# A change to a kernel

A Trainium2 kernel in raw Bass for eight cores. Each change is traced through the code before it is run; then its result is given, and at the end why.

## The inputs

From the reference program:

~~~python
D_MODEL = 1024
BATCH = 1
SEQ = 256
DEPTH = 1
MIX_WIDTH = D_MODEL
ATT_HEADS = 8
ATT_HEAD_DIM = 64
IDX_HEADS = 8
IDX_DIM = 64
TOPK_MAX = 256
RET_HEADS = 4
RET_QK_DIM = 128
RET_V_DIM = 128
ROPE_THETA = 10000.0
Q_BLOCK = 128
RET_CHUNK = 128
PEER_HEADS = 8
PEER_NKEYS = 128
PEER_KEY_DIM = 256
PEER_HALF = PEER_KEY_DIM // 2
PEER_TOPK = 16
N_EXPERTS = PEER_NKEYS * PEER_NKEYS
N_MOD = 6
EPS = 1e-6
IN_SPLITS = (ATT_HEADS * ATT_HEAD_DIM, ATT_HEADS * ATT_HEAD_DIM, ATT_HEADS * ATT_HEAD_DIM,
             IDX_HEADS * IDX_DIM, IDX_DIM, IDX_HEADS,
             RET_HEADS * RET_QK_DIM, RET_HEADS * RET_QK_DIM, RET_HEADS * RET_V_DIM, RET_HEADS * RET_V_DIM)
IN_COLS = (3 * ATT_HEADS * ATT_HEAD_DIM + IDX_HEADS * IDX_DIM + IDX_DIM + IDX_HEADS
           + 2 * RET_HEADS * RET_QK_DIM + 2 * RET_HEADS * RET_V_DIM)
kernel_name = "hymba_dsa_retnet_peer_adaln"
_drawn_inputs = setup_inputs
def setup_inputs(seed: int = 0) -> dict:
    key = jax.random.key(seed)
    ks = jax.random.split(key, 13)
    f = jnp.float32
    d = D_MODEL
    nrm = jax.random.normal
    return {
        "x": nrm(ks[0], (BATCH, SEQ, d), f),
        "c": nrm(ks[1], (BATCH, d), f),
        "w_ada": nrm(ks[2], (DEPTH, d, N_MOD * d), f) * (0.5 * d ** -0.5),
        "b_ada": 0.01 * nrm(ks[3], (DEPTH, N_MOD * d), f),
        "norm_mix_g": 1.0 + 0.01 * nrm(ks[4], (DEPTH, d), f),
        "w_in": nrm(ks[5], (DEPTH, d, IN_COLS), f) * d ** -0.5,
        "w_out": nrm(ks[6], (DEPTH, MIX_WIDTH, d), f) * MIX_WIDTH ** -0.5,
        "norm_ffn_g": 1.0 + 0.01 * nrm(ks[7], (DEPTH, d), f),
        "w_pq": nrm(ks[8], (DEPTH, d, PEER_HEADS * PEER_KEY_DIM), f) * d ** -0.5,
        "sub_keys": nrm(ks[9], (DEPTH, PEER_HEADS, 2, PEER_NKEYS, PEER_HALF), f) * PEER_HALF ** -0.5,
        "u_emb": nrm(ks[10], (DEPTH, N_EXPERTS, d), f) * d ** -0.5,
        "v_emb": nrm(ks[11], (DEPTH, N_EXPERTS, d), f) * PEER_HEADS ** -0.5,
        "norm_final_g": 1.0 + 0.01 * nrm(ks[12], (d,), f),
    }
def setup_inputs(seed=0):
    import zlib
    import numpy as np
    out = dict(_drawn_inputs(seed))
    spreads = {}
    factors = {'b_ada': 4.701, 'norm_mix_g': 8.0, 'norm_ffn_g': 26.604, 'norm_final_g': 33.309}
    for name, (base, spread) in spreads.items():
        noise = np.random.default_rng([zlib.crc32(name.encode()), seed]).standard_normal(out[name].shape)
        drawn = base * np.exp(spread * noise) if base else spread * noise
        out[name] = __import__('jax').numpy.asarray(drawn.astype(out[name].dtype))
    for name, factor in factors.items():
        out[name] = (out[name] * factor).astype(out[name].dtype)
    return out
~~~

## The kernel

This version passes the check below. Parts that the changes do not touch are left out, as marked.

~~~python
from contextlib import ExitStack
import numpy as np
import concourse.bass as bass
from concourse import mybir
F32 = mybir.dt.float32
U32 = mybir.dt.uint32
ALU = mybir.AluOpType
ACT = mybir.ActivationFunctionType
AX_X = mybir.AxisListType.X
CORES = 8
P = 128
D = 1024
KC = D // P
T = 256
TC = T // P
TO = T // CORES
TE = T + TO
G = P // TO
DQ = D // G
ATT_H, ATT_D = 8, 64
RET_H, RET_D = 4, 128
TOPK = min(256, T // 4)
PEER_H, NKEYS, PTOP = 8, 128, 16
QUADS = PEER_H // G
N_EXPERTS = NKEYS * NKEYS
N_MOD = 6
SH_M, SC_M, GT_M, SH_F, SC_F, GT_F = range(N_MOD)
EPS = 1e-6
NEG = -1.0e30
TAKEN = -3.0e38
UNIT = 2048
RING = 14
LHS_RING = 4
W_IN = ("qi", "ka", "qa", "va", "kr", "qr", "vr", "gr")
ROW_MODS = (GT_M, SC_F, SH_F)
STREAM = (("mod", SC_M), ("mod", SH_M), ("in", "qi"), ("in", "ka"), ("modT", GT_M), ("in", "qa"), ("in", "va"),
          ("in", "kr"), ("modT", SC_F), ("in", "qr"), ("in", "vr"), ("modT", SH_F), ("in", "gr"), ("out", 0), ("pq", 0),
          ("pq", 1), ("mod", GT_F))
UNITS_OF = {"mod": 4, "modT": 4, "in": 2, "out": 4, "pq": 4}
FIRST_UNIT = {}
USER = []
for _part in STREAM:
    FIRST_UNIT[_part] = len(USER)
    for _ in range(UNITS_OF[_part[0]]):
        _pe = _part[0] != "modT"
        USER.append((_pe, sum(u[0] == _pe for u in USER) + 1))
N_UNITS = len(USER)
PE_UNITS = sum(u[0] for u in USER)
N_GATHERS = QUADS * PTOP
N_SPLIT = 4
N_WHOLE = N_GATHERS - N_SPLIT
EIDS_AT = (0, PTOP // 2, PTOP)
FFN_GAIN_ROW = N_MOD * G
FIN_GAIN_ROW = FFN_GAIN_ROW + G
N_ROWS = FIN_GAIN_ROW + G
OWN = dict(c=(0, 8), half=(8, 10), quarter=(10, 14), row=(14, 15), token_of=(15, 16), token=(16, 17), decay=(17, 18),
           row_of_chunk=(18, 20))
OWN_W = 20
TAB = dict(att=(0, 128), ret=(128, 384))
TAB_W = 384
OWN_TAB = dict(att=(0, 64), ret=(64, 192))
KIWI = ATT_D + ATT_H
def build(nc, own_in, xT, stream, keys_in, rows_in, cols_in, kiwi_in, tables, experts, out):
    with ExitStack() as ctx:
        def sb(name, *dims, dt=F32):
            return ctx.enter_context(nc.sbuf_tensor(name, [P, *dims], dt))
        def sem(name):
            return ctx.enter_context(nc.semaphore(name))
        ring = [sb(f"ring{s}", UNIT) for s in range(RING)]
        h = sb("h", KC, TE)
        own = sb("own", OWN_W)
# ... lines 72 to 90 left out
        top = [0]
        def part(*dims, again=False):
            if again:
                top[0] = 0
            n = int(np.prod(dims))
            at = top[0]
            top[0] += n
            assert top[0] <= shared_w, top[0]
            v = shared[:, at:at + n]
            if len(dims) == 2:
                v = v.rearrange("p (a b) -> p a b", a=dims[0])
            return v
        squares = part(KC, TE)
        rot_key = part(TC, 512, again=True)
        rot_a, rot_b = part(512), part(512)
        kaT, krT = part(4, T), part(4, T)
        va, vr = part(TC, 512), part(TC, 512)
        h_spread = part(D, again=True)
        u_prod = part(D)
        qry, qryT, score = part(QUADS, 2 * P), part(QUADS, 2 * P), part(QUADS * 2, NKEYS)
        cand = [part(PTOP * PTOP) for _ in range(QUADS)]
        hit = [part(2 * PTOP * PTOP) for _ in range(QUADS)]
        ki_raw, ki2, kiT = sb("ki_raw", P), sb("ki2", TC, P), sb("kiT", T)
        q_rot = {w: sb(f"{w}_rot", P) for w in ("qi", "qa", "qr")}
        q_diag = {w: sb(f"{w}_diag", G, 2, TO) for w in ("qi", "qa")}
        qrT = sb("qrT", P)
        wi = sb("wi", QUADS)
        relu = sb("relu", QUADS, T)
        isc, mask = sb("isc", T), sb("mask", T)
        best = sb("best", 8)
        prob, probT = sb("prob", QUADS, T), sb("probT", QUADS, TC, P)
        row_max, row_sum = sb("row_max", QUADS), sb("row_sum", QUADS)
        mixT = sb("mixT", KC, TO)
        inner, innerT = sb("inner", T), sb("innerT", TC, P)
        gate, centred, ret, sq_junk = sb("gate", P), sb("centred", P), sb("ret", P), sb("sq_junk", P)
        g_mean, g_var = sb("g_mean", 1), sb("g_var", 1)
        x1, hf, hfT, wide_junk = sb("x1", DQ), sb("hf", DQ), sb("hfT", 2, P), sb("wide_junk", DQ)
        ss, rs = sb("ss", 1), sb("rs", 1)
        val = sb("val", QUADS * 2, PTOP)
        idx, idx_f = sb("idx", QUADS * 2, PTOP, dt=U32), sb("idx_f", QUADS * 2, PTOP)
        cval, cpos, cpos_8 = sb("cval", QUADS, PTOP), sb("cpos", QUADS, PTOP, dt=U32), sb("cpos_8", 8, dt=U32)
        rank, rank_f = sb("rank", QUADS * 2, PTOP, dt=U32), sb("rank_f", QUADS * 2, PTOP)
        pick_key = sb("pick_key", QUADS * 2, PTOP)
        eid = sb("eid", N_GATHERS, dt=U32)
        half_id = sb("half_id", 2, N_SPLIT, dt=U32)
        low, pick_gate, gate_sum = sb("low", QUADS), sb("pick_gate", QUADS, PTOP), sb("gate_sum", QUADS)
        dots, gelus = sb("dots", N_GATHERS), sb("gelus", N_GATHERS)
        lhs = [sb(f"lhs{i}", TO) for i in range(LHS_RING)]
        keys = h[:].rearrange("p k t -> p (k t)")[:, 0:2 * PEER_H * NKEYS].rearrange("p (a n) -> p a n", n=NKEYS)
        ps = ctx.enter_context(nc.psum_tensor("ps", [P, 8, 512], F32))
        def owned(name):
            return own[:, OWN[name][0]:OWN[name][1]]
        def tb(name):
            return tab[:, TAB[name][0]:TAB[name][1]]
        def own_tb(name):
            return own_tab[:, OWN_TAB[name][0]:OWN_TAB[name][1]]
        iota = key_at[:, 0:PTOP]
        def unit(n):
            return ring[n % RING]
        def made(part):
            return units_used, USER[FIRST_UNIT[part] + UNITS_OF[part[0]] - 1][1]
        def used(n):
            pe, count = USER[n] if n < N_UNITS else (True, PE_UNITS + n - N_UNITS + 1)
            return units_used if pe else mod_units_used, count
        MEAN, GAINS, C_ROW, X_OWN, OWN_ROWS = 7, 2, (0, 1), 3, 0
        MOD = {SC_M: 6, SH_M: 5, GT_M: 0, SC_F: 1, SH_F: 3, GT_F: 4}
        MODT = {SC_M: 3, SH_M: 4}
        KI_RAW, WI, KI, KIT = 7, 6, 4, 4
        Q = {"qi": 5, "qa": 6, "qr": 6}
        QT = {"qi": 3, "qa": 6, "qr": 6}
        KEYS = (0, 1)
        KT = {"ka": (4, 3), "kr": (5, 4)}
        VALUES = (2, 7)
        INDEX, ISC, LOGITS, PROBT, ATT = 7, 5, 5, 4, 3
        INNER, INNERT, GR, RET, RETT = 3, 4, 5, 6, 4
        MIXED, SUMS, HFT, QRYT, SCORE = 5, 6, 4, 7, 3
        QRY = (2, 6)
        SPREAD, EXPERTS = (0, 1), 5
# ... lines 169 to 175 left out
        keys_loaded = sem("keys_loaded")
        slot_loaded = [sem(f"slot_loaded{s}") for s in range(RING)]
        gathered = [sem(f"gathered{s}") for s in range(RING)]
        u_gathered = [sem(f"u_gathered{i}") for i in range(N_SPLIT)]
        v_gathered = [sem(f"v_gathered{i}") for i in range(N_SPLIT)]
        units_used, mod_units_used = sem("units_used"), sem("mod_units_used")
        v_chain, s_chain = sem("v_chain"), sem("s_chain")
# ... lines 183 to 196 left out
        k_rotated = {w: sem(f"{w}_rotated") for w in ("ka", "kr")}
        kT_ready = {w: sem(f"{w}T_ready") for w in ("ka", "kr")}
        kT_copied = {w: sem(f"{w}T_copied") for w in ("ka", "kr")}
        v_copied = {w: sem(f"{w}_copied") for w in ("va", "vr")}
        index_ready, relu_ready, isc_ready = sem("index_ready"), sem("relu_ready"), sem("isc_ready")
        logits_ready, shifted, exp_ready = sem("logits_ready"), sem("shifted"), sem("exp_ready")
        prob_ready, probT_ready, probT_copied = sem("prob_ready"), sem("probT_ready"), sem("probT_copied")
        att_ready, att_copied = sem("att_ready"), sem("att_copied")
        inner_ready, inner_decayed, innerT_ready, innerT_copied = (
            sem("inner_ready"), sem("inner_decayed"), sem("innerT_ready"), sem("innerT_copied"))
        gr_exp, ret_raw, g_eps, g_root = sem("gr_exp"), sem("ret_raw"), sem("g_eps"), sem("g_root")
        ret_ready, retT_ready, retT_copied = sem("ret_ready"), sem("retT_ready"), sem("retT_copied")
        x1_squares, x1_sums, x1_eps, x1_root = sem("x1_squares"), sem("x1_sums"), sem("x1_eps"), sem("x1_root")
        hf_ready, hfT_ready, hfT_copied = sem("hf_ready"), sem("hfT_ready"), sem("hfT_copied")
        qry_copied, qryT_ready, qryT_copied, score_copied = (sem("qry_copied"), sem("qryT_ready"), sem("qryT_copied"),
                                                             sem("score_copied"))
        scored = sem("scored")
        spread_ready, spread_copied = sem("spread_ready"), sem("spread_copied")
        eid_ready, gate_low, gate_exp = sem("eid_ready"), sem("gate_low"), sem("gate_exp")
        dot_ready, gelu_ready, lhs_ready = sem("dot_ready"), sem("gelu_ready"), sem("lhs_ready")
        x2_squares, x2_sums, x2_eps, x2_root = sem("x2_squares"), sem("x2_sums"), sem("x2_eps"), sem("x2_root")
        out_ready, stored = sem("out_ready"), sem("stored")
        def u_loaded(e, j):
            if j < N_WHOLE:
                e.wait_ge(gathered[j % RING], 16 * (j // RING + 1))
            else:
                e.wait_ge(u_gathered[j - N_WHOLE], 16)
        def v_loaded(e, j):
            if j < N_WHOLE:
                e.wait_ge(gathered[j % RING], 16 * (j // RING + 1))
            else:
                e.wait_ge(v_gathered[j - N_WHOLE], 16)
        half_rows = experts.rearrange("e (z d) -> (e z) d", z=2)
        block = ctx.enter_context(nc.Block())
        @block.sync
        def _(sp):
            sp.dma_start(own[:], own_in).then_inc(own_loaded, 16)
            for n in range(N_UNITS):
                if n >= RING:
                    sp.wait_ge(*used(n - RING))
                if n == FIRST_UNIT["in", "qi"]:
                    sp.dma_start(tab[:], tables).then_inc(tab_loaded, 16)
                sp.dma_start(unit(n)[:], stream[n]).then_inc(slot_loaded[n % RING], 16)
            sp.wait_ge(out_ready, 1)
            sp.dma_start(out, wide_junk[:]).then_inc(stored, 16)
            sp.wait_ge(stored, 16)
        @block.gpsimd
        def _(pool):
            pool.iota(key_at[:], [[1, T]], base=0, channel_multiplier=0, allow_small_or_imprecise_dtypes=True
                      ).then_inc(counted, 1)
            pool.iota(token_at[:], [[0, G], [1, TO]], base=0, channel_multiplier=0, allow_small_or_imprecise_dtypes=True
                      ).then_inc(counted, 1)
            pool.memset(rows[:], 0.0).then_inc(rows_cleared, 1)
            pool.dma_start(in_cols[:], cols_in).then_inc(cols_loaded, 16)
            pool.wait_ge(rows_cleared, 1)
            pool.dma_start(rows[0:N_ROWS, :], rows_in).then_inc(rows_loaded, 16)
            pool.dma_start(kiwi[:], kiwi_in).then_inc(kiwi_loaded, 16)
            for j in range(N_GATHERS):
                n = N_UNITS + j
                if j in EIDS_AT:
                    pool.wait_ge(eid_ready, EIDS_AT.index(j) + 1)
                pool.wait_ge(*used(n - RING))
                if j < N_WHOLE:
                    pool.indirect_dma_start(out=unit(n)[:], out_offset=None, in_=experts,
                                            in_offset=bass.IndirectOffsetOnAxis(ap=eid[:, j:j + 1], axis=0)
                                            ).then_inc(gathered[j % RING], 16)
                else:
                    i = j - N_WHOLE
                    pool.indirect_dma_start(out=unit(n)[:, 0:D], out_offset=None, in_=half_rows,
                                            in_offset=bass.IndirectOffsetOnAxis(ap=half_id[:, 0, i:i + 1], axis=0)
                                            ).then_inc(u_gathered[i], 16)
            for i in range(N_SPLIT):
                pool.indirect_dma_start(out=unit(N_UNITS + N_WHOLE + i)[:, D:2 * D], out_offset=None, in_=half_rows,
                                        in_offset=bass.IndirectOffsetOnAxis(ap=half_id[:, 1, i:i + 1], axis=0)
                                        ).then_inc(v_gathered[i], 16)
        @block.scalar
        def _(e):
            def copy(to, source, done):
                e.activation(to, source, ACT.Copy).then_inc(done, 1)
            e.dma_start(h[:], xT).then_inc(x_loaded, 16)
            e.wait_ge(own_loaded, 16)
            e.activation(c_tmp[:], owned("c"), ACT.Exp, scale=-1.0).then_inc(c_exp, 1)
            e.wait_ge(distance_ready, 1)
            e.activation(decay[:], distance[:], ACT.Exp, scale=owned("decay")).then_inc(decay_exp, 1)
            e.wait_ge(c_spread, 1)
            copy(c_row[:], ps[:, C_ROW[0]:C_ROW[0] + 2, :].rearrange("p a n -> p (a n)"), c_row_copied)
            e.wait_ge(x_loaded, 16)
            for i in range(2):
                half = slice(i * KC // 2, (i + 1) * KC // 2)
                e.activation(squares[:, half, :], h[:, half, :], ACT.Square).then_inc(squared, 1)
            e.wait_ge(x_own_ready, 1)
            copy(x_own[:], ps[:, X_OWN, 0:DQ], x_own_copied)
            e.wait_ge(mean_eps, 1)
            e.activation(rstd[:], rstd[:], ACT.Sqrt).then_inc(root_ready, 1)
            e.wait_ge(gains_ready, 1)
            copy(gains[:], ps[:, GAINS, :].rearrange("p (a n) -> p a n", a=2), gains_copied)
            for i, m in enumerate((SC_M, SH_M)):
                e.wait_ge(mod_ready, i + 1)
                copy(mod[:, m, :], ps[:, MOD[m], 0:DQ], mod_copied)
            e.wait_ge(affine_ready, 1)
            for k in range(0, KC, 2):
                e.activation(h[:, k, :], h[:, k, :], ACT.Identity, scale=mix_scale[:, k:k + 1],
                             bias=mix_shift[:, k:k + 1]).then_inc(h_even, 1)
            e.wait_ge(own_tab_ready, 1)
            copy(own_tab[:], ps[:, OWN_ROWS, 0:192], own_tab_copied)
            e.wait_ge(ki_raw_ready, 1)
# ... lines 303 to 305 left out
            def copy_keys(w, to):
                for c in range(TC):
                    e.wait_ge(kT_ready[w], c + 1)
                    copy(to[:, :, P * c:P * c + P], ps[:, KT[w][c], :].rearrange("p (g s) -> p g s", g=4), kT_copied[w])
            def copy_values(w, to):
                e.wait_ge(*made(("in", w)))
                for c in range(TC):
                    copy(to[:, c, :], ps[:, VALUES[c], :], v_copied[w])
# ... lines 314 to 360 left out
            copy(mod[:, GT_F, :], ps[:, MOD[GT_F], 0:DQ], mod_copied)
            for j in range(N_GATHERS):
                e.wait_ge(dot_ready, j + 1)
                e.activation(gelus[:, j:j + 1], dots[:, j:j + 1], ACT.Gelu).then_inc(gelu_ready, 1)
# ... lines 365 to 368 left out
        def _(e):
            steps = [0]
            def link(ins):
                steps[0] += 1
                ins.then_inc(v_chain, 1)
                e.wait_ge(v_chain, steps[0])
# ... lines 375 to 377 left out
            e.tensor_scalar(ident[:], key_at[:, 0:P], owned("row"), None, ALU.is_equal).then_inc(ident_ready, 1)
            e.tensor_scalar(distance[:], key_at[:], owned("token"), None, ALU.subtract).then_inc(distance_ready, 1)
            link(e.tensor_scalar(same_token[:], token_at[:], owned("token_of"), None, ALU.is_equal))
            e.wait_ge(c_exp, 1)
            link(e.tensor_scalar(c_tmp[:], c_tmp[:], 1.0, None, ALU.add))
            link(e.reciprocal(c_tmp[:], c_tmp[:]))
            e.tensor_tensor(c_col[:], owned("c"), c_tmp[:], ALU.mult).then_inc(c_ready, 1)
# ... lines 385 to 393 left out
            e.wait_ge(mean_ready, 1)
            e.tensor_scalar(rstd[:], ps[:, MEAN, 0:TE], EPS, None, ALU.add).then_inc(mean_eps, 1)
            e.wait_ge(root_ready, 1)
            link(e.reciprocal(rstd[:], rstd[:]))
            e.wait_ge(x_own_ready, 1)
            link(e.tensor_tensor(h[:], h[:], rstd[:, None, :].to_broadcast([P, KC, TE]), ALU.mult))
            def mod_columns(m):
                return ps[:, MODT[m], 0:2 * P].rearrange("p (i g t) -> p g i t", i=2, g=G)[:, :, :, 0]
            def by_quarter(columns):
                return columns.rearrange("p (g i) -> p g i", g=G)
            e.wait_ge(cols_loaded, 16)
            e.wait_ge(modT_ready, 1)
            e.scalar_tensor_tensor(out=by_quarter(mix_scale[:]), in0=mod_columns(SC_M), scalar=1.0, in1=by_quarter(in_cols[:, 0, :]),
                                   op0=ALU.add, op1=ALU.mult)
            e.wait_ge(modT_ready, 2)
            e.tensor_copy(by_quarter(mix_shift[:]), mod_columns(SH_M)).then_inc(affine_ready, 1)
            e.wait_ge(affine_ready, 1)
            for k in range(1, KC, 2):
                e.tensor_scalar(h[:, k, :], h[:, k, :], mix_scale[:, k:k + 1], mix_shift[:, k:k + 1], ALU.mult,
                                ALU.add).then_inc(h_odd, 1)
            def rotate(out, source, cos_sin, n, w, done, count=1):
                a = rot_a[:, 0:2 * n * w].rearrange("p (n z w) -> p n z w", n=n, z=2)
                b = rot_b[:, 0:2 * n * w].rearrange("p (n z w) -> p n z w", n=n, z=2)
                cos = cos_sin[:, None, None, 0:w].to_broadcast([P, n, 2, w])
                sin = cos_sin[:, None, None, w:2 * w].to_broadcast([P, n, 2, w])
                e.tensor_tensor(a, source, cos, ALU.mult)
                link(e.tensor_tensor(b, source, sin, ALU.mult))
                e.tensor_tensor(out[:, :, 0, :], a[:, :, 0, :], b[:, :, 1, :], ALU.subtract)
                e.tensor_tensor(out[:, :, 1, :], b[:, :, 0, :], a[:, :, 1, :], ALU.add).then_inc(done, 1)
                e.wait_ge(done, count)
            def pairs(v, n, w):
                return v.rearrange("p (n z w) -> p n z w", n=n, z=2)
            def row_modulation(i):
                for k in range(KC):
                    n = FIRST_UNIT["modT", ROW_MODS[i]] + k // 2
                    if k % 2 == 0:
                        e.wait_ge(slot_loaded[n % RING], 16 * (n // RING + 1))
                    w = unit(n)[:, D * (k % 2):D * (k % 2) + D]
                    last = e.tensor_tensor_reduce(w, w, c_row[:], 1.0, 0.0, ALU.mult, ALU.add, mod_col[:, i, k:k + 1])
                    if k % 2:
                        last.then_inc(mod_units_used, 1)
                e.wait_ge(*used(n))
                e.tensor_tensor(mod_col[:, i, :], mod_col[:, i, :], in_cols[:, 1 + i, :], ALU.add).then_inc(mod_col_ready, 1)
            e.wait_ge(c_row_copied, 1)
            e.wait_ge(tab_loaded, 16)
# ... lines 439 to 443 left out
            e.wait_ge(wi_ready, 1)
            e.tensor_scalar(wi[:], ps[:, WI, 0:QUADS], float(ATT_H) ** -0.5 * float(ATT_D) ** -0.5, None,
                            ALU.mult).then_inc(wi_copied, 1)
            def rotate_query(w):
                e.wait_ge(*made(("in", w)))
                n = P // RET_D if w == "qr" else P // ATT_D
                rotate(pairs(q_rot[w][:], n, 64 // n), pairs(ps[:, Q[w], 0:P], n, 64 // n),
                       own_tb("ret" if w == "qr" else "att"), n, 64 // n, q_rotated[w])
            def place_query(w):
                e.wait_ge(qT_ready[w], 1)
                source = ps[:, QT[w], 0:P].rearrange("p (g t) -> p g t", g=G)
                e.tensor_tensor(q_diag[w][:], source[:, :, None, :].to_broadcast([P, G, 2, TO]),
                                owned("half")[:, None, :, None].to_broadcast([P, G, 2, TO]),
                                ALU.mult).then_inc(q_placed[w], 1)
            def rotate_keys(w, n, width):
                e.wait_ge(*made(("in", w)))
                for c in range(TC):
                    table = tb("att" if w == "ka" else "ret")
                    rotate(pairs(rot_key[:, c, :], n, width), pairs(ps[:, KEYS[c], :], n, width),
                           table[:, 2 * width * c:2 * width * c + 2 * width], n, width, k_rotated[w], c + 1)
# ... lines 464 to 474 left out
            e.wait_ge(isc_ready, 1)
            link(e.tensor_tensor(isc[:], ps[:, ISC, 0:T], causal[:], ALU.add))
            for _ in range(TOPK // 8):
                link(e.max(best[:], isc[:]))
                link(e.match_replace(isc[:], best[:], isc[:], TAKEN))
            link(e.tensor_scalar(mask[:], isc[:], 0.5 * TAKEN, NEG, ALU.is_gt, ALU.mult))
            link(e.tensor_tensor(mask[:], mask[:], causal[:], ALU.add))
            place_query("qa")
            e.wait_ge(logits_ready, 1)
            link(e.scalar_tensor_tensor(out=prob[:], in0=ps[:, LOGITS, :].rearrange("p (a s) -> p a s", a=QUADS),
                                        scalar=float(ATT_D) ** -0.5, in1=mask[:, None, :].to_broadcast([P, QUADS, T]),
                                        op0=ALU.mult, op1=ALU.add))
            link(e.tensor_reduce(row_max[:], prob[:], AX_X, ALU.max))
            e.tensor_scalar(row_max[:], row_max[:], -1.0, None, ALU.mult).then_inc(shifted, 1)
# ... lines 489 to 497 left out
            e.wait_ge(inner_ready, 1)
            e.scalar_tensor_tensor(out=inner[:], in0=ps[:, INNER, 0:T], scalar=float(RET_D) ** -0.5, in1=decay[:],
                                   op0=ALU.mult, op1=ALU.mult).then_inc(inner_decayed, 1)
            e.wait_ge(gr_exp, 1)
            link(e.tensor_scalar(gate[:], gate[:], 1.0, None, ALU.add))
            link(e.reciprocal(gate[:], gate[:]))
            link(e.tensor_tensor(gate[:], ps[:, GR, 0:P], gate[:], ALU.mult))
            e.wait_ge(ret_raw, 1)
            link(e.tensor_reduce(g_mean[:], ps[:, RET, 0:P], AX_X, ALU.add))
            link(e.tensor_scalar(g_mean[:], g_mean[:], -1.0 / RET_D, None, ALU.mult))
            link(e.tensor_scalar(centred[:], ps[:, RET, 0:P], g_mean[:], None, ALU.add))
            link(e.tensor_tensor_reduce(sq_junk[:], centred[:], centred[:], 1.0 / RET_D, 0.0, ALU.mult, ALU.add, g_var[:]))
            e.tensor_scalar(g_var[:], g_var[:], EPS, None, ALU.add).then_inc(g_eps, 1)
            e.wait_ge(g_root, 1)
            link(e.reciprocal(g_var[:], g_var[:]))
# ... lines 513 to 516 left out
            link(e.scalar_tensor_tensor(out=mod[:, SC_F, :], in0=mod[:, SC_F, :], scalar=1.0, in1=gains[:, 0, :],
                                        op0=ALU.add, op1=ALU.mult))
            def add_and_square(source, gate_of, base, to, done):
                link(e.tensor_tensor(to, source, gate_of, ALU.mult))
                link(e.tensor_tensor(to, to, base, ALU.add))
                e.tensor_tensor_reduce(wide_junk[:], to, to, 1.0 / D, 0.0, ALU.mult, ALU.add, ss[:]).then_inc(done, 1)
            e.wait_ge(x_own_copied, 1)
            e.wait_ge(mod_copied, 5)
            e.wait_ge(*made(("out", 0)))
            add_and_square(ps[:, MIXED, 0:DQ], mod[:, GT_M, :], x_own[:], x1[:], x1_squares)
            e.wait_ge(x1_sums, 1)
            e.tensor_scalar(rs[:], ps[:, SUMS, 0:1], EPS, None, ALU.add).then_inc(x1_eps, 1)
            e.wait_ge(x1_root, 1)
            link(e.reciprocal(rs[:], rs[:]))
            link(e.scalar_tensor_tensor(out=hf[:], in0=x1[:], scalar=rs[:], in1=mod[:, SC_F, :], op0=ALU.mult,
                                        op1=ALU.mult))
            e.tensor_tensor(hf[:], hf[:], mod[:, SH_F, :], ALU.add).then_inc(hf_ready, 1)
            def first8(values, indices, source):
                link(e.max(values[:, 0:8], source))
                return e.max_index(indices[:, 0:8], values[:, 0:8], source)
            def next8(values, indices, source):
                link(e.match_replace(source, values[:, 0:8], source, TAKEN))
                link(e.max(values[:, 8:16], source))
                return e.max_index(indices[:, 8:16], values[:, 8:16], source)
            def add_pairs(q, n, out):
                link(e.tensor_tensor(out.rearrange("p (a b) -> p a b", a=n),
                                     val[:, 2 * q, 0:n, None].to_broadcast([P, n, n]),
                                     val[:, 2 * q + 1, None, 0:n].to_broadcast([P, n, n]), ALU.add))
            def name_experts(q, k0, k1, positions, n):
                both, picks = slice(2 * q, 2 * q + 2), slice(k0, k1)
                shape = [P, 2, k1 - k0, n]
                bits = n.bit_length() - 1
                e.tensor_copy(idx_f[:, both, 0:n], idx[:, both, 0:n])
                e.tensor_scalar(rank[:, 2 * q, picks], positions[:, picks], bits, None, ALU.logical_shift_right)
                link(e.tensor_scalar(rank[:, 2 * q + 1, picks], positions[:, picks], n - 1, None, ALU.bitwise_and))
                link(e.tensor_copy(rank_f[:, both, picks], rank[:, both, picks]))
                hits = hit[q][:, 0:2 * (k1 - k0) * n].rearrange("p (w k r) -> p w k r", w=2, r=n)
                link(e.tensor_tensor(hits, rank_f[:, both, picks, None].to_broadcast(shape),
                                     iota[:, None, None, 0:n].to_broadcast(shape), ALU.is_equal))
                link(e.tensor_tensor(hits, hits, idx_f[:, both, None, 0:n].to_broadcast(shape), ALU.mult))
                link(e.tensor_reduce(pick_key[:, both, picks], hits, AX_X, ALU.add))
                return e.scalar_tensor_tensor(out=eid[:, PTOP * q + k0:PTOP * q + k1], in0=pick_key[:, 2 * q, picks],
                                              scalar=float(NKEYS), in1=pick_key[:, 2 * q + 1, picks], op0=ALU.mult,
                                              op1=ALU.add)
            for q in range(QUADS):
                e.wait_ge(score_copied, q + 1)
                for w in range(2):
                    found = first8(val[:, 2 * q + w, :], idx[:, 2 * q + w, :], score[:, 2 * q + w, :])
                named = 0
                if q == 0:
                    link(found)
                    add_pairs(q, 8, cand[q][:, 0:64])
                    link(first8(cval[:, q, :], cpos_8[:], cand[q][:, 0:64]))
                    name_experts(q, 0, 8, cpos_8[:], 8).then_inc(eid_ready, 1)
                    named = 8
                for w in range(2):
                    found = next8(val[:, 2 * q + w, :], idx[:, 2 * q + w, :], score[:, 2 * q + w, :])
                link(found)
                add_pairs(q, PTOP, cand[q])
                link(first8(cval[:, q, :], cpos[:, q, :], cand[q]))
                link(next8(cval[:, q, :], cpos[:, q, :], cand[q]))
                e.tensor_scalar(low[:, q:q + 1], cval[:, q, 0:1], -1.0, None, ALU.mult).then_inc(gate_low, 1)
                last = name_experts(q, named, PTOP, cpos[:, q, :], PTOP)
                if q == QUADS - 1:
                    link(last)
                    for z in range(2):
                        last = e.tensor_scalar(half_id[:, z, :], eid[:, N_WHOLE:N_GATHERS], 2.0, float(z), ALU.mult,
                                               ALU.add)
                last.then_inc(eid_ready, 1)
            e.wait_ge(gate_exp, QUADS)
            link(e.reciprocal(gate_sum[:], gate_sum[:]))
            link(e.tensor_tensor(pick_gate[:], pick_gate[:], gate_sum[:, :, None].to_broadcast([P, QUADS, PTOP]),
                                 ALU.mult))
            gates = pick_gate[:].rearrange("p q k -> p (q k)")
            def weigh(j):
                e.wait_ge(gelu_ready, j + 1)
                if j >= LHS_RING:
                    e.wait_ge(*used(N_UNITS + j - LHS_RING))
                e.tensor_scalar(lhs[j % LHS_RING][:], same_token[:, 0:TO], gelus[:, j:j + 1], gates[:, j:j + 1], ALU.mult,
                                ALU.mult).then_inc(lhs_ready, 1)
            e.wait_ge(spread_copied, 2)
            for j in range(N_GATHERS):
                n = N_UNITS + j
                u_loaded(e, j)
                if j:
                    e.wait_ge(dot_ready, j)
                e.tensor_tensor_reduce(u_prod, unit(n)[:, 0:D], h_spread, 1.0, 0.0, ALU.mult, ALU.add,
                                       dots[:, j:j + 1]).then_inc(dot_ready, 1)
                if j:
                    weigh(j - 1)
            weigh(N_GATHERS - 1)
            e.wait_ge(mod_copied, N_MOD)
            e.wait_ge(*used(N_UNITS + N_GATHERS - 1))
            add_and_square(ps[:, EXPERTS, 0:DQ], mod[:, GT_F, :], x1[:], hf[:], x2_squares)
            e.wait_ge(x2_sums, 1)
            e.tensor_scalar(rs[:], ps[:, SUMS, 0:1], EPS, None, ALU.add).then_inc(x2_eps, 1)
            e.wait_ge(x2_root, 1)
            link(e.reciprocal(rs[:], rs[:]))
            e.scalar_tensor_tensor(out=wide_junk[:], in0=hf[:], scalar=rs[:], in1=gains[:, 1, :], op0=ALU.mult,
                                   op1=ALU.mult).then_inc(out_ready, 1)
        @block.tensor
        def _(e):
            def loaded(n):
                e.wait_ge(slot_loaded[n % RING], 16 * (n // RING + 1))
            def quarter(g):
                return slice(TO * g, TO * g + TO)
            def spread_row(at, row):
                for dq in range(G):
                    last = e.matmul(ps[quarter(dq), GAINS, at:at + DQ], ident[:, row + dq:row + dq + 1].to_broadcast([P, TO]),
                                    rows[:], start=True, stop=True)
                return last
            def modulation(m):
                for k in range(KC):
# ... lines 630 to 632 left out
                    for dq in range(G):
                        first = D * (k % 2) + DQ * dq
                        last = e.matmul(ps[quarter(dq), MOD[m], 0:DQ], c_col[:, k:k + 1].to_broadcast([P, TO]),
                                        unit(n)[:, first:first + DQ], start=(k == 0), stop=False)
                    if k % 2:
                        last.then_inc(units_used, 1)
# ... lines 639 to 643 left out
            def own(k):
                return h[:, k, T:TE]
            def input_unit(w, k):
                n = FIRST_UNIT["in", w] + 2 * k // KC
                if k % (KC // 2) == 0:
                    loaded(n)
                at = 512 * (k % (KC // 2))
                return unit(n)[:, at:at + 512]
            def project_own(w, bank):
                for k in range(KC):
                    block_w = input_unit(w, k)
                    for g in range(G):
                        last = e.matmul(ps[quarter(g), bank, 0:P], own(k), block_w[:, P * g:P * g + P], start=(k == 0),
                                        stop=(k == KC - 1))
                    if k % (KC // 2) == KC // 2 - 1:
                        last.then_inc(units_used, 1)
            def project_all(w, banks, among=None):
                for k in range(KC):
                    block_w = input_unit(w, k)
                    for c in range(TC):
                        last = e.matmul(ps[:, banks[c], :], h[:, k, P * c:P * c + P], block_w, start=(k == 0),
                                        stop=(k == KC - 1))
                    if k % (KC // 2) == KC // 2 - 1:
                        last.then_inc(units_used, 1)
                    if among and k == KC // 2:
                        among()
            def turn(bank, at, source):
                return e.transpose(ps[:, bank, at:at + P], source, ident[:])
            def spread_columns(columns, width, out):
                for k in range(KC):
                    last = e.matmul(out(k), columns[:, k:k + 1].to_broadcast([P, width]), ident[:], start=True, stop=True)
                return last
            e.wait_ge(ident_ready, 1)
            e.wait_ge(c_ready, 1)
# ... lines 678 to 721 left out
            def turn_index():
                e.wait_ge(ki_rotated, TC)
                for c in range(TC):
                    last = turn(KIT, P * c, ki2[:, c, :])
                last.then_inc(kiT_ready, 1)
                e.wait_ge(q_rotated["qi"], 1)
                turn(QT["qi"], 0, q_rot["qi"][:]).then_inc(qT_ready["qi"], 1)
            project_all("ka", KEYS, turn_index)
            def head_scores(w, bank, key_of, done):
                for g in range(G):
                    half = slice(2 * TO * (g % 2), 2 * TO * (g % 2) + 2 * TO)
                    last = e.matmul(ps[half, bank, T * (g // 2):T * (g // 2) + T],
                                    q_diag[w][:, g].rearrange("p e t -> p (e t)"), key_of(g), start=True, stop=True)
                last.then_inc(done, 1)
# ... lines 736 to 744 left out
            def turn_keys(w):
                for c in range(TC):
                    e.wait_ge(k_rotated[w], c + 1)
                    for g in range(4):
                        last = turn(KT[w][c], P * g, rot_key[:, c, P * g:P * g + P])
                    last.then_inc(kT_ready[w], 1)
# ... lines 751 to 774 left out
            def turn_retention():
                turn_keys("kr")
                e.wait_ge(q_rotated["qr"], 1)
                turn(QT["qr"], 0, q_rot["qr"][:]).then_inc(qT_ready["qr"], 1)
# ... lines 779 to 803 left out
            for k in range(KC):
# ... lines 805 to 809 left out
                for dq in range(G):
                    first = D * (k % 2) + DQ * dq
                    last = e.matmul(ps[quarter(dq), MIXED, 0:DQ], mixT[:, k, :], unit(n)[:, first:first + DQ],
                                    start=(k == 0), stop=(k == KC - 1))
                if k % 2:
                    last.then_inc(units_used, 1)
            def sum_quarters(squares_of, done):
                e.wait_ge(squares_of, 1)
                e.matmul(ps[:, SUMS, 0:1], same_token[:], ss[:], start=True, stop=True).then_inc(done, 1)
# ... lines 819 to 828 left out
            for q in range(QUADS):
                for k in range(KC):
# ... lines 831 to 833 left out
                    for g in range(G):
                        first = D * (k % 2) + 2 * P * g
                        last = e.matmul(ps[quarter(g), QRY[q], 0:2 * P], hfT[:, k % 2, TO * (k // 2):TO * (k // 2) + TO],
                                        unit(n)[:, first:first + 2 * P], start=(k == 0), stop=(k == KC - 1))
                    if k % 2:
                        last.then_inc(units_used, 1)
# ... lines 840 to 853 left out
            modulation(GT_F)
            for j in range(N_GATHERS):
                n = N_UNITS + j
                v_loaded(e, j)
                e.wait_ge(lhs_ready, j + 1)
                for dq in range(G):
                    first = D + DQ * dq
                    last = e.matmul(ps[quarter(dq), EXPERTS, 0:DQ], lhs[j % LHS_RING][:], unit(n)[:, first:first + DQ],
                                    start=(j == 0), stop=(j == N_GATHERS - 1))
                last.then_inc(units_used, 1)
            sum_quarters(x2_squares, x2_sums)
def _tables():
    t = np.arange(T, dtype=np.float32)
    att = (1.0 / (np.float32(10000.0) ** (np.arange(0, ATT_D, 2, dtype=np.float32) / ATT_D))).astype(np.float32)
    ret = (1.0 / (np.float32(10000.0) ** np.linspace(0.0, 1.0, RET_D // 2, dtype=np.float32))).astype(np.float32)
    def cos_sin(inv):
        ang = t[:, None] * inv[None, :]
        return np.concatenate([np.cos(ang), np.sin(ang)], axis=1).astype(np.float32)
    def keys(cs):
        return cs.reshape(TC, P, -1).transpose(1, 0, 2).reshape(P, -1)
    cs_att, cs_ret = cos_sin(att), cos_sin(ret)
    log_g = np.log(1.0 - 2.0 ** (-5.0 - np.arange(RET_H, dtype=np.float64)))
    p = np.arange(P)
    same = [p[:, None] // 64 == np.arange(2)[None, :], p[:, None] // TO == np.arange(G)[None, :], p[:, None], p[:, None] % TO]
    out = []
    for core in range(CORES):
        first = TO * core
        out.append(np.concatenate([*same, first + p[:, None] % TO, -log_g[p // TO, None],
                                   p[:, None] + P * np.arange(TC)[None, :] - first], axis=1).astype(np.float32))
    return out, np.concatenate([keys(cs_att), keys(cs_ret)], axis=1)
def kernel(x, c, w_ada, b_ada, norm_mix_g, w_in, w_out, norm_ffn_g, w_pq, sub_keys, u_emb, v_emb, norm_final_g):
    import concourse.bacc as bacc
    from concourse.bass_utils import run_bass_kernel_spmd as run
    x, c, w_ada, b_ada, norm_mix_g, w_in, w_out, norm_ffn_g, w_pq, sub_keys, u_emb, v_emb, norm_final_g = (
        np.asarray(a) for a in (x, c, w_ada, b_ada, norm_mix_g, w_in, w_out, norm_ffn_g, w_pq, sub_keys,
                                u_emb, v_emb, norm_final_g))
    def columns(v):
        return v.reshape(-1, P).T
    def units(w, per):
        return w.reshape(-1, per, P, w.shape[1]).transpose(0, 2, 1, 3).reshape(-1, P, UNIT)
    at = dict(qa=0, ka=512, va=1024, qi=1536, ki=2048, wi=2112, qr=2120, kr=2632, vr=3144, gr=3656)
    source = {("mod", m): units(w_ada[0][:, m * D:m * D + D], 2) for m in range(N_MOD)}
    source.update({("modT", m): units(w_ada[0][:, m * D:m * D + D].T, 2) for m in ROW_MODS})
    source.update({("in", w): units(w_in[0][:, at[w]:at[w] + 512], 4) for w in W_IN})
    source["out", 0] = units(w_out[0], 2)
    by_quad = w_pq[0].reshape(D, G, QUADS, 2 * P)
    source.update({("pq", q): units(by_quad[:, :, q].reshape(D, D), 2) for q in range(QUADS)})
    kiwi_cols = list(range(at["ki"], at["ki"] + ATT_D)) + [at["wi"] + G * a + g for g in range(G) for a in range(QUADS)]
    xT = x[0].reshape(T, KC, P).transpose(2, 1, 0)
    own_columns, tables = _tables()
    common = {
        "tables": tables,
        "stream": np.concatenate([source[part] for part in STREAM]),
        "keys_in": sub_keys[0].reshape(2 * PEER_H, NKEYS, P).transpose(2, 0, 1),
        "rows_in": np.concatenate([b_ada[0], norm_ffn_g[0], norm_final_g]).reshape(N_ROWS, DQ),
        "cols_in": np.stack([columns(norm_mix_g[0])] + [columns(b_ada[0][m * D:m * D + D]) for m in ROW_MODS], axis=1),
        "kiwi_in": w_in[0][:, kiwi_cols].reshape(KC, P, KIWI).transpose(1, 0, 2),
        "experts": np.concatenate([u_emb[0], v_emb[0]], axis=1),
    }
    common = {name: np.ascontiguousarray(a) for name, a in common.items()}
    maps = []
    for core in range(CORES):
        mine = slice(TO * core, TO * core + TO)
        maps.append({
            **common,
            "xT": np.ascontiguousarray(np.concatenate([xT, xT[:, :, mine]], axis=2)),
            "own_in": np.ascontiguousarray(np.concatenate([columns(c[0]), own_columns[core]], axis=1)),
        })
    nc = bacc.Bacc("TRN2", target_bir_lowering=False, num_devices=1)
    names = ("own_in", "xT", "stream", "keys_in", "rows_in", "cols_in", "kiwi_in", "tables", "experts")
    args = [nc.dram_tensor(n, maps[0][n].shape, F32, kind="ExternalInput").ap() for n in names]
    args.append(nc.dram_tensor("out", (P, DQ), F32, kind="ExternalOutput").ap())
    build(nc, *args)
    r = run(nc, maps, core_ids=list(range(CORES)))
    y = [np.asarray(r.results[core]["out"]).reshape(G, TO, DQ).transpose(1, 0, 2).reshape(TO, D) for core in range(CORES)]
    return np.concatenate(y).reshape(1, T, D)
~~~

## The check

Each version is built for the chip and then run in the instruction-level simulator with its race detector on. The run must end, and the outputs must be finite and agree with the reference within bounds. A version can fail by a data race, a semaphore race, a deadlock, NaN or inf, wrong values, a read of memory that it has not written, or a refusal by the build. The simulator fills memory that was never written with NaN and refuses most reads of bytes that still belong to an earlier tile.

## Change 1, to the kernel above

~~~diff
--- before.py
+++ after.py
@@ -29,6 +29,7 @@
 NEG = -1.0e30
 TAKEN = -3.0e38
 UNIT = 2048
+PITCH = UNIT + 64
 RING = 14
 LHS_RING = 4
 W_IN = ("qi", "ka", "qa", "va", "kr", "qr", "vr", "gr")
@@ -132,7 +133,6 @@
         rank, rank_f = sb("rank", QUADS * 2, PTOP, dt=U32), sb("rank_f", QUADS * 2, PTOP)
         pick_key = sb("pick_key", QUADS * 2, PTOP)
         eid = sb("eid", N_GATHERS, dt=U32)
-        half_id = sb("half_id", 2, N_SPLIT, dt=U32)
         low, pick_gate, gate_sum = sb("low", QUADS), sb("pick_gate", QUADS, PTOP), sb("gate_sum", QUADS)
         dots, gelus = sb("dots", N_GATHERS), sb("gelus", N_GATHERS)
         lhs = [sb(f"lhs{i}", TO) for i in range(LHS_RING)]
@@ -226,7 +226,6 @@
                 e.wait_ge(gathered[j % RING], 16 * (j // RING + 1))
             else:
                 e.wait_ge(v_gathered[j - N_WHOLE], 16)
-        half_rows = experts.rearrange("e (z d) -> (e z) d", z=2)
         block = ctx.enter_context(nc.Block())
         @block.sync
         def _(sp):
@@ -236,7 +235,7 @@
                     sp.wait_ge(*used(n - RING))
                 if n == FIRST_UNIT["in", "qi"]:
                     sp.dma_start(tab[:], tables).then_inc(tab_loaded, 16)
-                sp.dma_start(unit(n)[:], stream[n]).then_inc(slot_loaded[n % RING], 16)
+                sp.dma_start(unit(n)[:], stream[n, :, 0:UNIT]).then_inc(slot_loaded[n % RING], 16)
             sp.wait_ge(out_ready, 1)
             sp.dma_start(out, wide_junk[:]).then_inc(stored, 16)
             sp.wait_ge(stored, 16)
@@ -257,17 +256,18 @@
                     pool.wait_ge(eid_ready, EIDS_AT.index(j) + 1)
                 pool.wait_ge(*used(n - RING))
                 if j < N_WHOLE:
-                    pool.indirect_dma_start(out=unit(n)[:], out_offset=None, in_=experts,
+                    pool.indirect_dma_start(out=unit(n)[:], out_offset=None, in_=experts[:, 0:2 * D],
                                             in_offset=bass.IndirectOffsetOnAxis(ap=eid[:, j:j + 1], axis=0)
                                             ).then_inc(gathered[j % RING], 16)
                 else:
                     i = j - N_WHOLE
-                    pool.indirect_dma_start(out=unit(n)[:, 0:D], out_offset=None, in_=half_rows,
-                                            in_offset=bass.IndirectOffsetOnAxis(ap=half_id[:, 0, i:i + 1], axis=0)
+                    pool.indirect_dma_start(out=unit(n)[:, 0:D], out_offset=None, in_=experts[:, 0:D],
+                                            in_offset=bass.IndirectOffsetOnAxis(ap=eid[:, j:j + 1], axis=0)
                                             ).then_inc(u_gathered[i], 16)
             for i in range(N_SPLIT):
-                pool.indirect_dma_start(out=unit(N_UNITS + N_WHOLE + i)[:, D:2 * D], out_offset=None, in_=half_rows,
-                                        in_offset=bass.IndirectOffsetOnAxis(ap=half_id[:, 1, i:i + 1], axis=0)
+                j = N_WHOLE + i
+                pool.indirect_dma_start(out=unit(N_UNITS + j)[:, D:2 * D], out_offset=None, in_=experts[:, D:2 * D],
+                                        in_offset=bass.IndirectOffsetOnAxis(ap=eid[:, j:j + 1], axis=0)
                                         ).then_inc(v_gathered[i], 16)
         @block.scalar
         def _(e):
@@ -577,11 +577,6 @@
                 link(next8(cval[:, q, :], cpos[:, q, :], cand[q]))
                 e.tensor_scalar(low[:, q:q + 1], cval[:, q, 0:1], -1.0, None, ALU.mult).then_inc(gate_low, 1)
                 last = name_experts(q, named, PTOP, cpos[:, q, :], PTOP)
-                if q == QUADS - 1:
-                    link(last)
-                    for z in range(2):
-                        last = e.tensor_scalar(half_id[:, z, :], eid[:, N_WHOLE:N_GATHERS], 2.0, float(z), ALU.mult,
-                                               ALU.add)
                 last.then_inc(eid_ready, 1)
             e.wait_ge(gate_exp, QUADS)
             link(e.reciprocal(gate_sum[:], gate_sum[:]))
@@ -898,17 +893,19 @@
     source["out", 0] = units(w_out[0], 2)
     by_quad = w_pq[0].reshape(D, G, QUADS, 2 * P)
     source.update({("pq", q): units(by_quad[:, :, q].reshape(D, D), 2) for q in range(QUADS)})
+    def pitched(w):
+        return np.pad(w, [(0, 0)] * (w.ndim - 1) + [(0, PITCH - UNIT)])
     kiwi_cols = list(range(at["ki"], at["ki"] + ATT_D)) + [at["wi"] + G * a + g for g in range(G) for a in range(QUADS)]
     xT = x[0].reshape(T, KC, P).transpose(2, 1, 0)
     own_columns, tables = _tables()
     common = {
         "tables": tables,
-        "stream": np.concatenate([source[part] for part in STREAM]),
+        "stream": pitched(np.concatenate([source[part] for part in STREAM])),
         "keys_in": sub_keys[0].reshape(2 * PEER_H, NKEYS, P).transpose(2, 0, 1),
         "rows_in": np.concatenate([b_ada[0], norm_ffn_g[0], norm_final_g]).reshape(N_ROWS, DQ),
         "cols_in": np.stack([columns(norm_mix_g[0])] + [columns(b_ada[0][m * D:m * D + D]) for m in ROW_MODS], axis=1),
         "kiwi_in": w_in[0][:, kiwi_cols].reshape(KC, P, KIWI).transpose(1, 0, 2),
-        "experts": np.concatenate([u_emb[0], v_emb[0]], axis=1),
+        "experts": pitched(np.concatenate([u_emb[0], v_emb[0]], axis=1)),
     }
     common = {name: np.ascontiguousarray(a) for name, a in common.items()}
     maps = []
~~~

### Trace

1. The hunks, in order.
- `PITCH = UNIT + 64` adds a constant, 2112.
- `half_id` (SBUF, 2 x 4 uint32) is removed.
- The `half_rows` view of `experts` is removed.
- The sync queue's unit load now reads `stream[n, :, 0:UNIT]` into `unit(n)`, with the same semaphore.
- The whole gathers, j = 0..27, now read `experts[:, 0:2 * D]`, indexed by `eid[:, j:j + 1]`.
- The first-half split gathers, j = 28..31, read `experts[:, 0:D]` and index with `eid` instead of `half_id[:, 0]`.
- The second-half split gathers read `experts[:, D:2 * D]` with `eid` instead of `half_id[:, 1]`.
- The vector block that computed `half_id` goes, and with it one `link(last)`.
- On the host, `pitched` pads the last axis. It is applied to `stream` and `experts`.

2. The constant and the padding. For `stream`, `units(...)` ends in `reshape(-1, P, UNIT)`, so the concatenation is [units, 128, 2048]. The pad list is two (0, 0) pairs and (0, 64), giving [units, 128, 2112]. For `experts` the array is [16384, 2048] and becomes [16384, 2112]. Both keep float32 and go through `np.ascontiguousarray`. The DRAM tensors take `maps[0][n].shape`, so their declared shapes follow. The host side is consistent.

3. The unit count. Three "mod" parts give 12 units, three "modT" give 12, eight "in" give 16, "out" gives 4 and two "pq" give 8. `N_UNITS` is therefore 52, and `PE_UNITS` is 40.

4. The stream load. Does the slice keep both shapes equal? The destination is [128, 2048], and the source is 128 rows of 2048 elements at a step of 2112. n = 0 loads slot 0. n = 26 loads slot 12 after `sp.wait_ge(*used(12))`. n = 51 loads slot 9 after `used(37)`. Each row is a contiguous run of 8192 bytes, with 128 rows outermost. The Trainium skill's DMA page puts a 128-row pattern on 16 engines, so descriptors are far below the limit. `slot_loaded` still rises 16 per load. Nothing here breaks, and the 64 pad columns are never loaded.

5. Removed names. Does any printed line still read `half_id` or `half_rows`? Their only printed uses were the split gathers and the vector block, all replaced. Left-out lines cannot be checked, but the printed lines show no remaining use.

6. The removed `link(last)`. It put the last `eid` write in front of the `half_id` reads and made the vector engine wait. Does anything after it rely on that? For q = 1, `named` is 0, so `name_experts(1, 0, 16, ...)` writes `eid[:, 16:32]` in one instruction. That instruction now carries `last.then_inc(eid_ready, 1)`. The next vector lines wait for `gate_exp` and touch `gate_sum` and `pick_gate`, not `eid`. `then_inc` is attached once to this instruction, since `link` no longer adds `v_chain`. The chain count inside `link` is incremented per call, so one call fewer keeps it matched.

7. `eid_ready` against the gathers. The increments are: 1 after `eid[:, 0:8]`, 2 after `eid[:, 8:16]`, 3 after `eid[:, 16:32]`. Pool waits for 1 at j = 0, for 2 at j = 8 and for 3 at j = 16. The split gathers at j = 28..31 and the later loop over `i` come after the third wait on the same queue. The index bytes have landed before all of them.

8. Slots of the split gathers. At j = 28, n = 80 and the slot is 10. `used(66)` gives count 40 + 66 - 52 + 1 = 55, which means the expert matmuls for j = 14 are done. At j = 31, n = 83, slot 13, and `used(69)` gives count 58. The second-half gathers write columns 1024..2047 of the same slots after those waits. `u_gathered` and `v_gathered` remain one semaphore per piece, each reaching 16. Ordering is intact.

9. Addressing of the whole gathers. By what distance does one index step move in DRAM? The index applies on axis 0 of the view passed as `in_`. In the version before, `experts` has 2048 columns and steps 2048, so shape and stride agree. `half_rows` also agrees: 1024 columns, step 1024. The new `experts[:, 0:2 * D]` is the first indirect source where they differ: 2048 columns, step 2112. The Trainium skill does not say which of the two scales the offset, and the call carries no explicit step.

10. What the printed code suggests about that scale. With scaling by stride, the old first-half gather could have been `experts[:, 0:D]` with `eid` itself, costing no extra work. Instead the old code built `2 * eid + z` in `half_id`, stalled on `link(last)`, and gathered from a view whose row is exactly as wide as its step. That effort is natural if the scale is the product of the sizes after the axis. It is an indication, not proof.

11. Following that reading with numbers. For expert e = 1 the whole gather would start at element 2048, while the row starts at 2112. It would take the 64 zero pads and then the first 1984 elements of row 1. For e = 1000 the start is 2048000 against 2112000, about 30 rows early. The split gathers would use scale 1024, so e = 1000 lands at 1024000, in row 484. All such addresses are inside the tensor and written. `u_prod`, `dots` and the expert matmuls would be finite but belong to other experts, and the output would leave its bounds. By stride, the same e = 1000 lands on 2112000 and is right.

12. The second-half source also starts at a nonzero offset, element 1024 of row 0. The earlier version never passed an indirect source with a nonzero start. If the builder refuses such a base, the build stops first. No line settles that. If the base is accepted and the scale is the stride, element 2112 e + 1024 is the `v_emb` half.

13. Weighing. Host padding, stream loads, semaphores and slot reuse hold. The remaining exposure is the indirect source whose width and pitch differ, in all 36 gathers, plus a nonzero base in four. Wrong expert rows, finite and in bounds, look the likeliest outcome. A refusal of the offset base comes next, and a pass remains possible if the index is scaled by the view's stride.

Verdict before the run: it gives wrong values (chance of passing: 40 in 100).

### Result

The version was refused by the build.

~~~text
AssertionError: indirect_dma_start: the indexed AP [[2112, 16384], [1, 2048]] (in_ when in_offset is given, out when out_offset is given) must be contiguous. The chip reads each indexed row at base + index * (product of the sizes after the offset axis) and ignores the AP's strides. Index a contiguous view instead, for example flatten the tensor and multiply the indices by the real row stride.
  line 923, in kernel: build(nc, *args)
  line 242, in build: @block.gpsimd
  line 259, in _: pool.indirect_dma_start(out=unit(n)[:], out_offset=None, in_=experts[:, 0:2 * D],
~~~

## Why change 1 failed

Another version passed the same check. Against the failing version:

~~~diff
--- before.py
+++ after.py
@@ -133,6 +133,7 @@
         rank, rank_f = sb("rank", QUADS * 2, PTOP, dt=U32), sb("rank_f", QUADS * 2, PTOP)
         pick_key = sb("pick_key", QUADS * 2, PTOP)
         eid = sb("eid", N_GATHERS, dt=U32)
+        half_id = sb("half_id", 2, N_SPLIT, dt=U32)
         low, pick_gate, gate_sum = sb("low", QUADS), sb("pick_gate", QUADS, PTOP), sb("gate_sum", QUADS)
         dots, gelus = sb("dots", N_GATHERS), sb("gelus", N_GATHERS)
         lhs = [sb(f"lhs{i}", TO) for i in range(LHS_RING)]
@@ -226,6 +227,7 @@
                 e.wait_ge(gathered[j % RING], 16 * (j // RING + 1))
             else:
                 e.wait_ge(v_gathered[j - N_WHOLE], 16)
+        half_rows = experts.rearrange("e (z d) -> (e z) d", z=2)
         block = ctx.enter_context(nc.Block())
         @block.sync
         def _(sp):
@@ -256,18 +258,17 @@
                     pool.wait_ge(eid_ready, EIDS_AT.index(j) + 1)
                 pool.wait_ge(*used(n - RING))
                 if j < N_WHOLE:
-                    pool.indirect_dma_start(out=unit(n)[:], out_offset=None, in_=experts[:, 0:2 * D],
+                    pool.indirect_dma_start(out=unit(n)[:], out_offset=None, in_=experts,
                                             in_offset=bass.IndirectOffsetOnAxis(ap=eid[:, j:j + 1], axis=0)
                                             ).then_inc(gathered[j % RING], 16)
                 else:
                     i = j - N_WHOLE
-                    pool.indirect_dma_start(out=unit(n)[:, 0:D], out_offset=None, in_=experts[:, 0:D],
-                                            in_offset=bass.IndirectOffsetOnAxis(ap=eid[:, j:j + 1], axis=0)
+                    pool.indirect_dma_start(out=unit(n)[:, 0:D], out_offset=None, in_=half_rows,
+                                            in_offset=bass.IndirectOffsetOnAxis(ap=half_id[:, 0, i:i + 1], axis=0)
                                             ).then_inc(u_gathered[i], 16)
             for i in range(N_SPLIT):
-                j = N_WHOLE + i
-                pool.indirect_dma_start(out=unit(N_UNITS + j)[:, D:2 * D], out_offset=None, in_=experts[:, D:2 * D],
-                                        in_offset=bass.IndirectOffsetOnAxis(ap=eid[:, j:j + 1], axis=0)
+                pool.indirect_dma_start(out=unit(N_UNITS + N_WHOLE + i)[:, D:2 * D], out_offset=None, in_=half_rows,
+                                        in_offset=bass.IndirectOffsetOnAxis(ap=half_id[:, 1, i:i + 1], axis=0)
                                         ).then_inc(v_gathered[i], 16)
         @block.scalar
         def _(e):
@@ -577,6 +578,11 @@
                 link(next8(cval[:, q, :], cpos[:, q, :], cand[q]))
                 e.tensor_scalar(low[:, q:q + 1], cval[:, q, 0:1], -1.0, None, ALU.mult).then_inc(gate_low, 1)
                 last = name_experts(q, named, PTOP, cpos[:, q, :], PTOP)
+                if q == QUADS - 1:
+                    link(last)
+                    for z in range(2):
+                        last = e.tensor_scalar(half_id[:, z, :], eid[:, N_WHOLE:N_GATHERS], 2.0, float(z), ALU.mult,
+                                               ALU.add)
                 last.then_inc(eid_ready, 1)
             e.wait_ge(gate_exp, QUADS)
             link(e.reciprocal(gate_sum[:], gate_sum[:]))
@@ -905,7 +911,7 @@
         "rows_in": np.concatenate([b_ada[0], norm_ffn_g[0], norm_final_g]).reshape(N_ROWS, DQ),
         "cols_in": np.stack([columns(norm_mix_g[0])] + [columns(b_ada[0][m * D:m * D + D]) for m in ROW_MODS], axis=1),
         "kiwi_in": w_in[0][:, kiwi_cols].reshape(KC, P, KIWI).transpose(1, 0, 2),
-        "experts": pitched(np.concatenate([u_emb[0], v_emb[0]], axis=1)),
+        "experts": np.concatenate([u_emb[0], v_emb[0]], axis=1),
     }
     common = {name: np.ascontiguousarray(a) for name, a in common.items()}
     maps = []
~~~

The refusal comes from the first indirect gather, `in_=experts[:, 0:2 * D]`. The host change `"experts": pitched(...)` makes each row 2112 elements, while the slice keeps 2048 of them, so the view is `[[2112, 16384], [1, 2048]]`. The rule comes from the message: the indexed AP must be contiguous, because a row is read at base + index * (product of the sizes after the offset axis), whatever the strides. That product is 2048 and the real pitch is 2112, so the builder's assertion fires while `build(nc, *args)` issues the Pool queue's instructions, before anything can run.

The last hunk of the repair removes the padding from `experts`, and `in_=experts` indexes the whole tensor, whose width and step are both 2048. The split gathers `experts[:, 0:D]` and `experts[:, D:2 * D]` break the same rule: 1024 wide, with a step of 2112, and 2048 even without the padding. The repair therefore restores `half_rows`, 1024 wide with step 1024, and the `half_id` values 2 * eid + z. This is a cure: index scale and row pitch agree again. The padded `stream` stays, since its load `stream[n, :, 0:UNIT]` is a plain DMA with no index.

On a chip. The build refuses this version, so no program exists and nothing reaches a chip.

The trace in hindsight. Steps 9 to 11 found the right place and the right scale, but step 13 ranked "Wrong expert rows, finite and in bounds" first. That assumed the builder would accept a view whose width and pitch differ. Refusal was considered only for another reason, the nonzero base in step 12, and the pass was left at 40.

The printed code carried the evidence. The old `half_rows = experts.rearrange("e (z d) -> (e z) d", z=2)` with `half_id` costs an extra link and two instructions where a column slice would have cost none, which points to an index scaled by the view's width; the message confirms it. Both numbers of the mismatch, 2048 and 2112, stand in the call and in `PITCH`, where a builder can compare them. That it does compare them is not printed before the message.

Step 9 calls the whole gather the first source where width and step differ; that holds in order, though all three new views differ. The arithmetic of step 11, such as 2048000 against 2112000, is sound; its wrong output is not run. Steps 2 to 8 hold.

To carry over. When a change pads or column-slices a tensor that an indirect DMA indexes, compare the product of the sizes after the offset axis with the real row stride. If they differ, expect the builder to refuse the view; index a contiguous view with rescaled indices instead.
